# Decoder with convolution, state-space layer and two gated feed-forward layers

A Trainium2 kernel in Tile, and a series of changes to it. Each change is traced through the code, then its result is given.

The kernel keeps activations as blocks of 128 features by 1088 columns in the 32 slots of the tag `big`, and sends intermediate results through DRAM tiles. The dense layers' matrix products run on TensorE with operands split into a high and a low part; the feed-forward layers use Strassen's seven products, with sums formed on VectorE and GpSimd. `ffn_down` takes the products in the order 2, 4, 6, 1, 3, 5, 7, collects banks into `xr`, adds squares into `ss` for the next norm, and runs product 7 as two sweeps of 272 columns. Chunk generators (`step_scales`, `finish`) turn the sums of squares into scales and, for the last layer, into `yT`. Semaphores come from recorded tile accesses, so what the author must balance is the slot count of each tag and the place in the code of each access.

## The inputs

The reference program's inputs, by name, type and shape:

~~~text
x_prompt: float32 [1, 1024, 1024]
x_sample: float32 [8, 8, 1024]
cache_conv: float32 [1, 8, 30, 1024]
state_ssm_re: float32 [1, 8, 64, 64]
state_ssm_im: float32 [1, 8, 64, 64]
norm_mix: float32 [2, 1024]
norm_ffn: float32 [2, 1024]
norm_final: float32 [1024]
conv_w_pw1: float32 [1, 1024, 2048]
conv_b_pw1: float32 [1, 2048]
conv_w_dw: float32 [1, 31, 1024]
conv_b_dw: float32 [1, 1024]
conv_ln_g: float32 [1, 1024]
conv_ln_b: float32 [1, 1024]
conv_w_pw2: float32 [1, 1024, 1024]
ssm_lam_re: float32 [1, 64, 64]
ssm_lam_im: float32 [1, 64, 64]
ssm_log_dt: float32 [1, 64]
ssm_b_re: float32 [1, 64, 64, 16]
ssm_b_im: float32 [1, 64, 64, 16]
ssm_c_re: float32 [1, 64, 16, 64]
ssm_c_im: float32 [1, 64, 16, 64]
ssm_d: float32 [1, 1024]
ssm_w_glu: float32 [1, 1024, 2048]
ssm_b_glu: float32 [1, 2048]
ffn_w_gate: float32 [2, 1024, 2816]
ffn_w_up: float32 [2, 1024, 2816]
ffn_w_down: float32 [2, 2816, 1024]
~~~

## The kernel

This version passes the check below. Parts that the changes do not touch are left out, as marked.

~~~python
import math
from contextlib import ExitStack, contextmanager
import concourse.bass as bass
import concourse.tile as tile
from concourse import mybir
from concourse._compat import with_exitstack
F32 = mybir.dt.float32
F32R = mybir.dt.float32r
I32 = mybir.dt.int32
AF = mybir.ActivationFunctionType
ALU = mybir.AluOpType
P = 128
D = 1024
NFB = D // P
SEQ = 1024
NB, NS = 8, 8
L = 8
NCK = SEQ // L
NCOL = NB + NCK
NT = L * NCOL
DFF = 2816
NFF = DFF // P
W = 31
HIST = W - 1
WIN = HIST + NS
NM = 5
PADC = NM - 1
YLAG = 2
LAG = 2
G, C, PS = 64, 16, 64
GF = P // C
GU = GF // 2
NU = G // GU
TU = (0, 2)
NLV = 7
EPS = 1e-6
TB = 68
CH = ((0, 408), (408, 408), (816, 272))
HT, QT = NT // 2, NT // 4
NPR, NKP = NFF // 2, NFB // 2
K_GM0, K_GF0, K_GM1, K_GF1, K_GFIN = 0, 8, 16, 24, 32
K_B1V, K_B1G, K_BDW, K_LNG, K_LNB, K_BGV, K_BGG = 40, 48, 56, 64, 72, 80, 88
K_TAP = 96
K_DREP = K_TAP + NFB * W
K_GREP = K_DREP + G
K_MC = K_GREP + G
K_MJ = K_MC + C
K_SIG = K_MJ + L
K_KR, K_KI = K_SIG + 1, K_SIG + 2
K_ID = K_SIG + 4
K_RJ = K_ID + P
NK = K_RJ + P + L
@with_exitstack
def decoder_kernel(ctx: ExitStack, tc: tile.TileContext, A):
    nc = tc.nc
    V, S, PE, GP, SP = nc.vector, nc.scalar, nc.tensor, nc.gpsimd, nc.sync
    cpool = ctx.enter_context(tc.tile_pool(name="cpool", bufs=1))
    spool = ctx.enter_context(tc.tile_pool(name="spool", bufs=2))
    wpool = ctx.enter_context(tc.tile_pool(name="wpool", bufs=3))
    bpool = ctx.enter_context(tc.tile_pool(name="bpool", bufs=32))
    psum = ctx.enter_context(tc.tile_pool(name="psum", bufs=6, space=bass.MemoryType.PSUM))
    paux = ctx.enter_context(tc.tile_pool(name="paux", bufs=2, space=bass.MemoryType.PSUM))
    dram = ctx.enter_context(tc.tile_pool(name="dram", bufs=1, space=bass.MemoryType.DRAM))
    cst = cpool.tile([P, NK], F32, name="cst")
    ident = cst[:, K_ID : K_ID + P]
    ones = cpool.tile([P, P], F32, name="ones")
    GP.memset(ones, 1.0)
    def big(name, dt=F32):
        return bpool.tile([P, NT], dt, tag="big", name=name)
    def claim(t):
        GP.memset(t[:, :1], 0.0)
    @contextmanager
    def later(n):
        at = tc.cur_priority
        tc.cur_priority = at + n
        yield
        tc.cur_priority = at
    def col(k, i=0):
        return cst[:, k + i : k + i + 1]
    def mm_bank(name):
        return psum.tile([P, 512], F32, tag="mm", name=name)
    def aux_bank(name):
        return paux.tile([P, 512], F32, tag="aux", name=name)
    def banks(name):
        return [mm_bank(f"{name}_{i}") for i in range(3)]
    def fetch_weight(src, name):
        w = wpool.tile([P, D], F32, tag="w", name=name, bufs=3)
        SP.dma_start(w, src)
        return w, name
    def split_weight(w, name):
        wh = wpool.tile([P, D], F32R, tag="wg", name=f"{name}h", bufs=6)
        S.activation(wh, w, AF.Copy)
        wl = wpool.tile([P, D], F32R, tag="wg", name=f"{name}l", bufs=6)
        V.tensor_sub(wl, w, wh.bitcast(F32))
        return wh, wl
    def load_weight(src, name):
        return split_weight(*fetch_weight(src, name))
    def product(ps, w, wcols, x, first, last, chunks=range(len(CH))):
        wh, wl = w[0][:, wcols], w[1][:, wcols]
        for i, (a, b) in enumerate(((wh, x[0]), (wh, x[1]), (wl, x[0]))):
            for c in chunks:
                o, n = CH[c]
                PE.matmul(ps[c][:, :n], a, b[:, o : o + n], start=first and i == 0, stop=last and i == 2)
    def kcols(k):
        return slice(k * P, (k + 1) * P)
    def split_scaled(x, gain, name):
        h = big(f"{name}h", F32R)
        S.activation(h, x, AF.Copy, scale=gain)
        lo = big(f"{name}l", F32R)
        V.scalar_tensor_tensor(lo, x, gain, h.bitcast(F32), op0=ALU.mult, op1=ALU.subtract)
        return h, lo
    def split(x, name):
        h = big(f"{name}h", F32R)
        S.activation(h, x, AF.Copy)
        lo = big(f"{name}l", F32R)
        V.tensor_sub(lo, x, h.bitcast(F32))
        return h, lo
    def feature_sum(accs, o, n, scale, add, name):
# ... lines 119 to 126 left out
        s = spool.tile([TB, nb], F32, tag="st", name=f"{name}s", bufs=8)
        V.tensor_scalar(s, ps[:TB, :nb], scale, add, op0=ALU.mult, op1=ALU.add)
        return s
    def inv_sqrt(s, name, E=V, between=lambda: None):
        sh = list(s.shape)
        q, t = [spool.tile(sh, F32, tag="st", name=f"{name}{i}", bufs=8) for i in "qt"]
# ... lines 133 to 144 left out
        return q
    def diagonal(q, o, n, name, place=big, E=V):
        dg = place(f"{name}dg")
        nb = n // TB
        E.tensor_mul(
            dg[:TB, :n].rearrange("p (c t) -> p c t", t=TB),
            ident[:TB, :TB].unsqueeze(1).to_broadcast([TB, nb, TB]),
            q[:, :nb].unsqueeze(2).to_broadcast([TB, nb, TB]),
        )
        return dg
    def spread(q, out, o, n, name, place=big, at=0):
        dg = diagonal(q, o, n, name, place)
        for i, (co, cn) in enumerate(CH):
            if o <= co < o + n:
                ps = aux_bank(f"{name}p{i}")
                PE.matmul(ps[:, :cn], ones[:TB], dg[:TB, co - o : co - o + cn], start=True, stop=True)
                S.activation(out[:, co - at : co - at + cn], ps[:, :cn], AF.Copy)
    def spread_steps(q, ps, o, n, name, E):
        dg = diagonal(q, o, n, name, E=E)
        for j in range(o // NCOL, (o + n) // NCOL):
            PE.matmul(
                ps[:, :NCOL],
                cst[:TB, K_RJ + L - j : K_RJ + L - j + P],
                dg[:TB, j * NCOL - o : (j + 1) * NCOL - o],
                start=o == HT and j == o // NCOL,
                stop=o == QT and j == (o + n) // NCOL - 1,
            )
    class SquareSum:
        def __init__(self, name, piece=big, pool=lambda fb, o: False):
            self.name, self.piece, self.pool, self.k = name, piece, pool, 0
            self.acc, self.begun = None, set()
        def add(self, x, fb, o=0, n=NT):
            c = slice(o, o + n)
            E = GP if self.pool(fb, o) else V
            if self.acc is None:
                self.acc = big(f"{self.name}acc")
            acc = self.acc[:, c]
            if o not in self.begun:
                self.begun.add(o)
                S.activation(acc, x[:, c], AF.Square)
            else:
                self.k += 1
                t = self.piece(f"{self.name}sq{self.k}")
                S.activation(t[:, :n], x[:, c], AF.Square)
                E.tensor_add(acc, acc, t[:, :n])
        def inv(self, o, n, E=V):
            nm = f"{self.name}_{o}"
            return inv_sqrt(feature_sum([self.acc], o, n, 1.0 / D, EPS, nm), nm, E)
# ... lines 193 to 212 left out
    prev = cpool.tile([TB, NT // TB], F32, name="prev")
    V.tensor_copy(prev, q)
    ssm = {}
    def ssm_parameters():
# ... lines 217 to 222 left out
        def small(keep=False, w=1):
            if keep:
                n[0] += 1
                return cpool.tile(cp, F32, name=f"sk{n[0]}")
            place = next(p for p in scratch if p[1] + w <= NT // G)
            t, o = place
            place[1] = o + w
            return t[:, o * G : (o + w) * G]
# ... lines 231 to 276 left out
        zc = cpool.tile([P, NLV, G], F32, name="zc")
        zs = cpool.tile([P, NLV, G], F32, name="zs")
# ... lines 279 to 328 left out
        V.scalar_tensor_tensor(kci, cfi, col(K_KR), t1, op0=ALU.mult, op1=ALU.subtract)
        def cmul(outr, outi, xr, xi):
            V.tensor_mul(t1, xr, ar)
            V.tensor_mul(t2, xi, ai)
            V.tensor_sub(outr, t1, t2)
            V.tensor_mul(t1, xr, ai)
            V.tensor_mul(t2, xi, ar)
            V.tensor_add(outi, t1, t2)
        Ar = cpool.tile([P, G, L + 1], F32, name="Ar")
        Ai = cpool.tile([P, G, L + 1], F32, name="Ai")
# ... lines 339 to 352 left out
        ed = dram.tile([2, C, L, G, P], F32, name="edup")
        ssm.update(Ar=Ar, Ai=Ai, m8=m8, zc=zc, zs=zs, kcr=kcr, kci=kci, p8=p8, q8=q8, e=e, et=et, ed=ed)
        for nm in ("v1", "w1", "tt", "tc", "ts"):
            ssm[nm] = [dram.tile([P, D], F32, name=f"st_{nm}{fb}") for fb in range(NFB)]
    def transpose_powers():
        e, et = ssm["e"], ssm["et"]
        for b in range(2):
            ps = aux_bank(f"et{b}")
            for j in range(4):
                jj = b * 4 + j
                PE.transpose(ps[:, j * P : (j + 1) * P], e[:, jj * P : (jj + 1) * P], ident)
            S.activation(et[:, b * 512 : (b + 1) * 512], ps, AF.Copy)
    def replicate_powers(c0, n):
        et, ed = ssm["et"], ssm["ed"]
        for c in range(c0, c0 + n):
            for r in range(2):
                S.dma_start(
                    ed[r, c].rearrange("j g h -> g j h"),
                    et[r * G : (r + 1) * G, : L * P].rearrange("g (j h) -> g j h", h=P),
                )
    def ssm_tables(pool, u):
# ... lines 374 to 377 left out
        def buf():
            n[0] += 1
            if pool is None:
                return big(f"b{u}_{n[0]}")[:, :576]
            return pool.tile([P, 576], F32, tag="b", name=f"b{u}_{n[0]}", bufs=5)
        def keep(t, kind):
            SP.dma_start(ssm[kind][fb][:, half * 512 : (half + 1) * 512], t[:, :512])
# ... lines 385 to 402 left out
        else:
            bc = pool.tile([P, 5, GU, C], F32, tag="bc", name=f"bc{u}", bufs=1)
            xb = pool.tile([P, 3, GU, C], F32, tag="xb", name=f"xb{u}", bufs=1)
# ... lines 406 to 470 left out
    ASUM = {
# ... lines 472 to 479 left out
    BSUM = {
# ... lines 481 to 488 left out
    def operand(out, n, spec, get, E, temp):
        x = get(spec[0])
        if len(spec) > 1:
            t = temp()
            (E.tensor_add if spec[2] > 0 else E.tensor_sub)(t, x, get(spec[1]))
            x = t
        S.activation(out[:, :n], x, AF.Copy)
        V.tensor_sub(out[:, n : 2 * n], x, out[:, :n].bitcast(F32))
    def halfprod(ps, a, ac, an, b, first, last, subs=(0, 1), at=0):
        for i, (ah, bh) in enumerate(((0, 0), (0, 1), (1, 0))):
            for s in subs:
                bo = bh * HT + s * QT
                mm = PE.matmul(
                    ps[s - at][:, :QT],
                    a[:, ah * an + ac : ah * an + ac + P],
                    b[:, bo : bo + QT],
                    start=first and i == 0,
                    stop=last and i == 2,
                )
        return mm
    xd = [[dram.tile([P, NT], F32, name=f"xd{i}_{fb}") for fb in range(NFB)] for i in range(2)]
    td = [[dram.tile([P, 2, NT], F32, name=f"td{i}_{q}") for q in range(NPR)] for i in range(2)]
    class Mixed:
        def __init__(self, layer, gain, name, scale, pool):
            self.layer, self.gain, self.name, self.scale, self.pool = layer, gain, name, scale, pool
            self.k, self.xs, self.b, self.ratio = 0, [], {}, None
            self.ss = SquareSum(name, self.temp, lambda fb, o: fb < NFB - 2)
        def temp(self, nm=""):
            self.k += 1
            return self.pool.tile([P, HT], F32, tag="tmp", name=f"{self.name}t{self.k}", bufs=2)
        def feed(self, fb):
            x = xt[fb]
            SP.dma_start(xd[self.layer][fb], x)
            t = x if fb < NFB - 2 else big(f"{self.name}xs{fb}")
            squares = lambda: [self.ss.add(x, fb, o, HT) for o in (0, HT)]
            if t is x:
                squares()
            V.scalar_tensor_tensor(t, x, col(self.gain, fb), self.scale, op0=ALU.mult, op1=ALU.mult)
            self.xs.append(t)
            if fb % 2 and fb < NFB - 1:
                self.combine(4, fb // 2)
            if t is not x:
                squares()
        def combine(self, i, p):
            def get(w):
                return self.xs[2 * p + int(w[0]) - 1][:, (int(w[1]) - 1) * HT : int(w[1]) * HT]
            self.b[i, p] = big(f"{self.name}b{i}_{p}", F32R)
            operand(self.b[i, p], HT, BSUM[i], get, V if p == NKP - 1 or p % 2 and i != 4 else GP, self.temp)
        def some(self, i):
            for p in range(NKP):
                if (i, p) not in self.b:
                    self.combine(i, p)
        def before(self, i):
            if i == 4:
                self.some(4)
                self.some(2)
        def after(self, i, last):
# ... lines 546 to 548 left out
            elif i == 2:
                with tc.issue_after(self.sums_after.ins):
                    q = self.ss.inv(0, NT)
                t = spool.tile([TB, NT // TB], F32, tag="st", name=f"{self.name}ratio", bufs=8)
# ... lines 553 to 561 left out
    def ffn_up(layer, name, mixed, tp, extra=None):
        comb = mixed.b
        shares = {
            4: (("21", 1, 1, 0), ("11", 1, 1, 0)),
            2: (("21", 1, 0, 1), ("22", -1, 1, 0)),
            3: (("12", 1, 1, 0), ("22", 1, 0, 0)),
            5: (("12", 1, 0, 1), ("11", -1, 0, 0)),
            1: (("22", 1, 0, 0), ("11", 1, 0, 0)),
            6: (("22", 1, 0, 1),),
            7: (("11", 1, 0, 1),),
        }
        def seven(kind, q, c, done, first=False):
            raw = {}
            nm = f"{name}{kind}{q}"
            for k, h in enumerate((("11", "22"), ("21", "12"))):
                w = wpool.tile([P, D], F32, tag="w", name=f"{nm}_{k}", bufs=3)
                SP.dma_start(w, A[kind][layer, q, :, k * D : (k + 1) * D])
                for i, b in enumerate(h):
                    raw[b] = w[:, i * 512 : (i + 1) * 512]
            for i, share in shares.items():
                g = wpool.tile([P, D], F32R, tag="wg", name=f"{nm}a{i}", bufs=6)
                operand(g, 512, ASUM[i], raw.get, GP, lambda: tp.tile([P, 512], F32, tag="ws", name=f"{nm}s{i}", bufs=2))
                ps = [mm_bank(f"{nm}m{i}_{s}") for s in range(2)]
                if first:
                    mixed.before(i)
                for p in range(NKP):
                    mm = halfprod(ps, g, p * P, 512, comb[i, p], p == 0, p == NKP - 1)
                if first:
                    mixed.after(i, mm)
                for w, sign, begin, last in share:
                    for s in range(2):
                        t, m = c[w][:, s * QT : (s + 1) * QT], ps[s][:, :QT]
                        if begin:
                            S.activation(t, m, AF.Copy, scale=float(sign))
                        else:
                            (V.tensor_add if sign > 0 else V.tensor_sub)(t, t, m)
                    if last:
                        done(w)
        for q in range(NPR):
            t0, t1 = big(f"{name}t{q}_0"), big(f"{name}t{q}_1")
            c = {"11": t0[:, :HT], "12": t0[:, HT:], "21": t1[:, :HT], "22": t1[:, HT:]}
            def gated(w):
                o = (int(w[1]) - 1) * HT
                r = mixed.ratio[:, o : o + HT]
                GP.tensor_mul(c[w], c[w], r)
                S.activation(c[w], c[w], AF.Silu)
                GP.tensor_mul(c[w], c[w], r)
            seven("gate", q, c, gated, q == 0)
            if extra is not None:
                extra(2 * q)
            t = big(f"{name}u{q}")
            u = {"21": t[:, :HT], "12": t[:, HT:]}
            u.update({w: mixed.temp() for w in ("11", "22")})
            def product(w):
                (V if w[0] == "1" else GP).tensor_mul(c[w], c[w], u[w])
            seven("up", q, u, product)
            SP.dma_start(td[layer][q][:, 0], t0)
            SP.dma_start(td[layer][q][:, 1], t1)
            if extra is not None:
                extra(2 * q + 1)
    def ffn_down(layer, name, on_chunk, on_block, before_last, tp):
        order = (2, 4, 6, 1, 3, 5, 7)
        into = {
            4: (("21", 1), ("11", 1)),
# ... lines 626 to 632 left out
        NJ = NFB // 2
        kept = {}
        def raw(side, w, p, i):
            pp = p // 2
            key = (side, w, pp, i if side == "b" and w in ("12", "21") else 0)
            n = 512 if side == "a" else HT
            if key not in kept:
                t = kept[key] = big(f"{name}{side}{w}_{pp}_{i}")
                m = min(2, NPR - 2 * pp)
                if side == "a":
                    k = ("11", "22", "21", "12").index(w)
                    SP.dma_start(
                        t[:, : m * n].rearrange("p (t c) -> p t c", t=m),
                        A["down"][layer, k, 2 * pp : 2 * pp + m].rearrange("t p c -> p t c"),
                    )
                else:
                    for e in range(m):
                        par, o = int(w[0]) - 1, (int(w[1]) - 1) * HT
                        SP.dma_start(t[:, e * n : (e + 1) * n], td[layer][2 * pp + e][:, par, o : o + HT])
            return kept[key][:, (p % 2) * n : (p % 2 + 1) * n]
        def operands(i, p):
            last = i == order[-1]
            if last and p > 2:
                ga = big(f"{name}da{i}_{p}", F32R)
            else:
                ga = wpool.tile([P, D], F32R, tag="wg", name=f"{name}da{i}_{p}", bufs=6)
            if last and p < NPR - 3:
                gb = big(f"{name}db{i}_{p}", F32R)
            else:
                gb = tp.tile([P, NT], F32R, tag="bg", name=f"{name}db{i}_{p}", bufs=3)
            nm = f"{name}d{i}_{p}"
            operand(
                ga, 512, ASUM[i], lambda w: raw("a", w, p, i), GP,
                lambda: tp.tile([P, 512], F32, tag="ws", name=f"{nm}s", bufs=2),
            )
            operand(
                gb, HT, BSUM[i], lambda w: raw("b", w, p, i), GP if last and p % 2 else V,
                lambda: tp.tile([P, HT], F32, tag="bs", name=f"{nm}t", bufs=2),
            )
            return ga, gb
        def quarter(j, w):
            o = (int(w[1]) - 1) * HT
            return xr[2 * j + int(w[0]) - 1][:, o : o + HT]
        def collect(i, j, bank, s):
            for w, sign in into[i]:
                c = quarter(j, w)[:, s * QT : (s + 1) * QT]
                (V.tensor_add if sign > 0 else V.tensor_sub)(c, c, bank[:, :QT])
        def piece(nm):
            return tp.tile([P, HT], F32, tag="bs", name=nm, bufs=2)
        ss = SquareSum(f"{name}n", piece, lambda fb, o: o >= HT or fb % 2)
        def done(j, w, o=None, n=HT):
            fb = 2 * j + int(w[0]) - 1
            o = (int(w[1]) - 1) * HT if o is None else o
            if on_block is not None:
                on_block(fb, o, n)
            return fb, o
        xr, early, begun = [], [], {}
        for i in order[:-1]:
            ps = []
            for j in range(NJ):
                bank = mm_bank if j < 3 else aux_bank
                ps.append([bank(f"{name}d{i}_{j}_{s}") for s in range(2)])
            groups = [(0, 1)] + [(p,) for p in range(2, NPR - 2)] + [(NPR - 2, NPR - 1)]
            for g in groups:
                ops = begun.pop(i) if i in begun else [operands(i, p) for p in g]
                for j in range(NJ):
                    for p, (ga, gb) in zip(g, ops):
                        halfprod(ps[j], ga, j * P, 512, gb, p == 0, p == NPR - 1)
                if i == order[-2] and g[0] >= 5:
                    early.append(operands(order[-1], len(early)))
                if i == order[-2] and g[0] == 2:
                    for j in range(NJ):
                        ss.add(xr[2 * j + 1], 2 * j + 1, HT, HT)
            if not xr:
                for fb in range(NFB):
                    xr.append(big(f"{name}xr{fb}"))
                    SP.dma_start(xr[fb], xd[layer][fb])
                xt[:] = xr
            k = order[order.index(i) + 1]
            if k != order[-1]:
                begun[k] = [operands(k, p) for p in groups[0]]
            for j in range(NJ):
                for s in range(2):
                    collect(i, j, ps[j][s], s)
                if i == 4:
                    done(j, "21")
                if i == 3:
                    done(j, "22")
                if i == 5:
                    fb, o = done(j, "12")
                    ss.add(xr[fb], fb, o, HT)
        for j in range(NJ):
            for s in range(2):
                ss.add(xr[2 * j + 1], 2 * j + 1, s * QT, QT)
        if before_last is not None:
            before_last()
        i = order[-1]
        ops = early
        gens = []
        def follow(k, mm):
            with tc.issue_after(mm.ins):
                next(gens[k], None)
        def begin(o, mm):
            gens.append(on_chunk(ss, o, QT))
            follow(-1, mm)
        def outputs(k):
            for _ in gens[k]:
                pass
        bank = [mm_bank(f"{name}d{i}_{j}_0") for j in range(NJ)]
        for p in range(NPR):
            if p >= len(ops):
                ops.append(operands(i, p))
            for j in range(NJ):
                mm = halfprod([bank[j]], ops[p][0], j * P, 512, ops[p][1], p == 0, p == NPR - 1, (0,))
            if p in (5, 6):
                begin(HT + (p - 5) * QT, mm)
        follow(0, mm)
        follow(1, mm)
        squares = [big(f"{name}sq_{s}") for s in range(2)]
        def end(j, s):
            collect(i, j, bank[j], s)
            ss.piece = lambda nm: squares[s][:, j * QT : (j + 1) * QT]
            fb, o = done(j, "11", s * QT, QT)
            ss.add(xr[fb], fb, o, QT)
        for j in range(NJ):
            end(j, 0)
        bank = [mm_bank(f"{name}d{i}_{j}_1") for j in range(NJ)]
        for j in range(NJ):
            for p in range(NPR):
                mm = halfprod([bank[j]], ops[p][0], j * P, 512, ops[p][1], p == 0, p == NPR - 1, (1,), 1)
            if j < NJ - 1:
                end(j, 1)
            if j == 0:
                begin(0, mm)
            if j == 1:
                follow(2, mm)
                outputs(0)
                outputs(1)
        end(NJ - 1, 1)
        begin(QT, mm)
        outputs(2)
        outputs(3)
    yt = []
    with tc.tile_pool(name="conv", bufs=2) as cv:
        def pointwise(fb):
            if fb == 0:
                wv, wg = first_w
            else:
                wv = load_weight(A["pw1"][fb], f"pv{fb}")
                wg = load_weight(A["pw1"][NFB + fb], f"pg{fb}")
            pv, pg = banks(f"pv{fb}"), banks(f"pg{fb}")
            if fb == 0:
                for k in range(NFB):
                    product(pv, wv, kcols(k), xn[k], k == 0, k == NFB - 1)
                    product(pg, wg, kcols(k), xn[k], k == 0, k == NFB - 1)
            else:
                for p, w in ((pv, wv), (pg, wg)):
                    for k in range(NFB):
                        product(p, w, kcols(k), xn[k], k == 0, k == NFB - 1)
            v, sg = big(f"v{fb}"), big(f"sg{fb}")
            for p, (o, n) in zip(pv, CH):
                V.tensor_mul(v[:, o : o + n], p[:, :n], rs[:, o : o + n])
            for p, (o, n) in zip(pg, CH):
                V.tensor_mul(sg[:, o : o + n], p[:, :n], rs[:, o : o + n])
            S.activation(sg, sg, AF.Sigmoid, bias=col(K_B1G, fb))
            V.scalar_tensor_tensor(v, v, col(K_B1V, fb), sg, op0=ALU.add, op1=ALU.mult)
            return v
        def toeplitz(wr, fb, q):
            shp = [P, 2 * NM, C, L]
            t = cv.tile(shp, F32, tag="tz", name=f"tz{fb}_{q}", bufs=3)
            (V if fb >= NFB - 2 and q % 2 else GP).tensor_mul(
                t,
                wr[:, q * 2 * NM : (q + 1) * 2 * NM].unsqueeze(2).to_broadcast(shp),
                cst[:, K_MC : K_MC + C].unsqueeze(1).unsqueeze(3).to_broadcast(shp),
            )
            return t
        def relayout(fb, v):
            f0 = slice(fb * P, (fb + 1) * P)
            vj = v.rearrange("p (j n) -> p j n", n=NCOL)
            vs = dram.tile([P, L, NCK], F32, name=f"vs{fb}")
            SP.dma_start(vs, vj[:, :, NB:])
            u = big(f"u{fb}")
            uv = u[:, : GF * (PADC + NCK)].rearrange("p (g n) -> p g n", g=GF)
            GP.memset(uv[:, :, :PADC], 0.0)
            SP.dma_start(uv[:, :, PADC:], vs.rearrange("(g c) j n -> (c j) g n", g=GF))
            tail = cv.tile([P, L, 4], F32, tag="tail", name=f"tail{fb}")
            V.tensor_copy(tail, vj[:, :, NCOL - 4 :])
            SP.dma_start(A["vtail"][f0], tail)
            win = cv.tile([P, NB, WIN], F32, tag="win", name=f"win{fb}")
# ... lines 822 to 825 left out
            ysm = y.rearrange("p (j n) -> p j n", n=NCOL)[:, :, :NB].rearrange("p j b -> p b j")
            V.tensor_scalar(ysm, win[:, :, 0:NS], col(K_TAP, fb * W), None, op0=ALU.mult)
            for k in range(1, W):
                V.scalar_tensor_tensor(
                    ysm, win[:, :, k : k + NS], col(K_TAP, fb * W + k), ysm, op0=ALU.mult, op1=ALU.add
                )
            wr = cv.tile([P, GF * NM, L], F32, tag="wr", name=f"wr{fb}")
            SP.dma_start(wr, A["wrep"][fb])
            return uv, wr, y
        def depthwise(fb, uv, wr, y):
            yu = big(f"yu{fb}")
            yuv = yu[:, : GF * NCK].rearrange("p (g n) -> p g n", g=GF)
            ys = dram.tile([P, L, NCK], F32, name=f"ys{fb}")
            for h in range(2):
                ps = aux_bank(f"dw{fb}_{h}")
                for g in range(GU):
                    if g % 2 == 0:
                        tz = toeplitz(wr, fb, h * 2 + g // 2)
                    for m in range(NM):
# ... lines 845 to 850 left out
                        )
                evac = S.activation(yu[:, h * 512 : (h + 1) * 512], ps, AF.Copy)
                hp = slice(h * PS, (h + 1) * PS)
                SP.dma_start(
# ... lines 855 to 887 left out
        silu = spool.tile([P, 1], F32, tag="silu", name="silu", bufs=1)
# ... lines 889 to 908 left out
    with tc.tile_pool(name="lnp", bufs=2) as lp:
        def chunk_tile(tag, name, bufs=2):
            return lp.tile([P, CH[0][1]], F32, tag=tag, name=name, bufs=bufs)
# ... lines 912 to 921 left out
        def sums(o, n):
# ... lines 923 to 931 left out
            var, sm = [lp.tile([TB, nb], F32, tag="ls", name=f"ls{o}_{i}", bufs=6) for i in range(2)]
# ... lines 933 to 935 left out
        def scales(o, n, var, sm, between):
            sq = lp.tile(list(sm.shape), F32, tag="lm", name=f"lm{o}", bufs=2)
# ... lines 938 to 948 left out
        def apply(o, n, lr, lm):
            c = slice(o, o + n)
            def low(fb):
                h, lo = yn[fb]
                V.tensor_sub(lo[:, c], yt[fb][:, c], h[:, c].bitcast(F32))
            last = [None, None]
            for fb in range(NFB):
# ... lines 956 to 964 left out
                if fb > 0:
                    low(fb - 1)
                yield
            low(NFB - 1)
        work = iter(())
        stats = [sums(o, n) for o, n in CH]
        for (o, n), st in zip(CH, stats):
            pair = scales(o, n, *st, lambda: next(work, None))
            for _ in work:
                pass
            work = apply(o, n, *pair)
        for _ in work:
            pass
    xt = []
    with ExitStack() as st:
        mix, tp, tab = [st.enter_context(tc.tile_pool(name=nm, bufs=2)) for nm in ("mix0", "up0", "tab")]
        ahead = 3
        p2w = [load_weight(A["pw2"][fb], f"pw2_{fb}") for fb in range(ahead)]
        p2p = [[None] * len(CH) for _ in range(ahead)]
        for ci in range(len(CH)):
            for fb in range(ahead):
                p2p[fb][ci] = mm_bank(f"p2_{fb}_{ci}")
            for k in range(NFB):
                for fb in range(ahead):
                    product(p2p[fb], p2w[fb], kcols(k), yn[k], k == 0, k == NFB - 1, (ci,))
            if ci == 0:
                for fb in range(NFB):
                    xt.append(big(f"xr{fb}"))
                    SP.dma_start(xt[fb], A["xT"][fb * P : (fb + 1) * P])
            for fb in range(ahead):
                o, n = CH[ci]
                V.tensor_add(xt[fb][:, o : o + n], xt[fb][:, o : o + n], p2p[fb][ci][:, :n])
        scale0 = big("scale0")
        spread(prev, scale0, 0, NT, "scale0")
        mixed = Mixed(0, K_GF0, "f0", scale0, mix)
        for fb in range(ahead):
            mixed.feed(fb)
        for fb in range(ahead, NFB):
            t = xt[fb]
            w = load_weight(A["pw2"][fb], f"pw2_{fb}")
            ps = banks(f"p2_{fb}")
# ... lines 1006 to 1009 left out
            mixed.feed(fb)
            if fb < ahead + 2:
                rotations(NFB - 2 + fb - ahead)
            if fb == ahead:
                for u in range(TU[0], TU[1]):
                    with later(1000):
                        for _ in ssm_tables(tab, u):
                            pass
        def tables(f):
            if f < NU - TU[1]:
                for _ in ssm_tables(tab, f + TU[1]):
                    pass
        ffn_up(0, "f0", mixed, tp, tables)
    stash = {}
    def load_stash(fb):
        stash[fb] = {}
        for nm in ("v1", "w1", "tt", "tc", "ts"):
            if fb >= 3 and nm in ("tc", "ts"):
                t = wpool.tile([P, D], F32, tag="wg", name=f"ld_{nm}{fb}", bufs=6)
            else:
                t = big(f"ld_{nm}{fb}")
            SP.dma_start(t[:, :D], ssm[nm][fb])
            stash[fb][nm] = t
    hs = [dram.tile([P, L, NCOL], F32, name=f"hs{fb}") for fb in range(NFB)]
    rsu = cpool.tile([P, NCOL], F32, name="rsu")
    step_ps = []
    def store_x(fb, o, n):
        js = slice(o // NCOL, (o + n) // NCOL)
        SP.dma_start(hs[fb][:, js], xt[fb][:, o : o + n].rearrange("p (j n) -> p j n", n=NCOL))
    def step_scales(ss, o, n):
        E = V if o == QT else GP
        q = ss.inv(o, n, E)
        V.tensor_copy(prev[:, o // TB : (o + n) // TB], q)
        yield
        if not step_ps:
            step_ps.append(aux_bank("steps"))
        spread_steps(q, step_ps[0], o, n, f"steps{o}", E)
    with tc.tile_pool(name="down0", bufs=2) as tp:
        ffn_down(0, "f0", step_scales, store_x, lambda: load_stash(0), tp)
    yn = []
    su = {}
    def load_u(fb):
        su[fb] = big(f"su{fb}").rearrange("p (g n) -> p g n", g=GF)
        return SP.dma_start(su[fb], hs[fb].rearrange("(g c) j n -> (c j) g n", g=GF))
    with tc.tile_pool(name="ssm", bufs=6) as sm:
        s0 = sm.tile([P, G, NB], F32, tag="s0", name="s0", bufs=1)
        pend = sm.tile([P, G, NB], F32, tag="pend", name="pend", bufs=1)
        fc = sm.tile([P, G], F32, tag="fc", name="fc", bufs=1)
        fs = sm.tile([P, G], F32, tag="fs", name="fs", bufs=1)
        def swapped(fb):
# ... lines 1060 to 1064 left out
            else:
                GP.tensor_mul(su[fb], su[fb], rsu.unsqueeze(1).to_broadcast([P, GF, NCOL]))
            st = stash[fb]
            v1 = st["v1"][:, :D].rearrange("p (g h q) -> p g h q", h=2, q=PS)
# ... lines 1069 to 1072 left out
            for i in range(2):
                S.activation(v1x[:, :, i], v1[:, :, 1 - i], AF.Copy)
                S.activation(w1s[i * PS : (i + 1) * PS, :D], w1[(1 - i) * PS : (2 - i) * PS, :D], AF.Copy)
            st.update(v1v=v1, v1x=v1x, w1s=w1s)
        halves = {}
        def state_inputs(fb, hf):
            st, uv = stash[fb], su[fb]
            pst = aux_bank(f"pq{fb}_{hf}")
            p1 = [mm_bank(f"p1_{fb}_{hf}_{pr}") for pr in range(2)]
            halves[fb, hf] = p1, pst
            for k in range(GU):
                gl = hf * GU + k
                p1v = p1[k // 2][:, : 2 * NCOL].rearrange("p (g n) -> p g n", g=2)
                PE.matmul(
                    p1v[:, k % 2], st["v1v"][:, gl].rearrange("p h q -> p (h q)"), uv[:, gl], start=True, stop=True
                )
                PE.matmul(
                    pst[:, k * NCK : (k + 1) * NCK],
                    st["v1x"][:, gl].rearrange("p h q -> p (h q)"),
                    uv[:, gl, NB:],
                    start=True,
                    stop=True,
                )
        def states(fb, hf):
# ... lines 1097 to 1103 left out
            rot, rt, cw = [sm.tile([P, 576], F32, tag="r", name=f"r{fb}_{hf}_{i}") for i in range(3)]
# ... lines 1105 to 1109 left out
            for pr in range(2):
                p1v = p1[pr][:, : 2 * NCOL].rearrange("p (g n) -> p g n", g=2)
                q = slice(pr * 2, pr * 2 + 2)
                V.tensor_mul(rotv[:, q], p1v[:, :, NB:], cosv[:, q])
                S.activation(pend[:, g0 + pr * 2 : g0 + pr * 2 + 2], p1v[:, :, :NB], AF.Copy)
            V.tensor_mul(rt[:, :512], pst, st["ts"][:, o : o + 512])
            V.tensor_add(rot[:, :512], rot[:, :512], rt[:, :512])
# ... lines 1117 to 1132 left out
            halves[fb, hf] = cwv, swv
        def outputs(fb, hf, yu):
            st, uv = stash[fb], su[fb]
            cwv, swv = halves.pop((fb, hf))
            for pr in range(2):
                py = (mm_bank if pr == 0 else aux_bank)(f"py{fb}_{hf}_{pr}")
                pyv = py[:, : 2 * NCOL].rearrange("p (g n) -> p g n", g=2)
                for i in range(2):
                    k = pr * 2 + i
                    gl = hf * GU + k
                    gc = slice(gl * P, (gl + 1) * P)
                    PE.matmul(pyv[:, i], st["tt"][:, gc], uv[:, gl], start=True, stop=False)
                    PE.matmul(pyv[:, i], st["w1"][:, gc], cwv[:, k, :NCOL], start=False, stop=False)
                    PE.matmul(pyv[:, i], st["w1s"][:, gc], swv[:, k, :NCOL], start=False, stop=True)
                gl = hf * GU + pr * 2
                S.activation(yu[:, gl * NCOL : (gl + 2) * NCOL], py[:, : 2 * NCOL], AF.Gelu_apprx_tanh)
        gs = [dram.tile([P, L, NCOL], F32, name=f"gs{fb}") for fb in range(NFB)]
        def store_y(fb, yu):
            S.dma_start(gs[fb].rearrange("(g c) i n -> (c i) g n", g=GF), yu.rearrange("p (g n) -> p g n", g=GF))
        def load_y(fb):
            y = big(f"sy{fb}")
            SP.dma_start(y.rearrange("p (j n) -> p j n", j=L), gs[fb])
            return y
        def halved(fb, y):
            h, lo = big(f"g{fb}h", F32R), big(f"g{fb}l", F32R)
            S.activation(h, y, AF.Copy)
            GP.tensor_sub(lo, y, h.bitcast(F32))
            return h, lo
# ... lines 1161 to 1171 left out
        for fb in range(NFB):
# ... lines 1173 to 1178 left out
            for hf in range(2):
# ... lines 1180 to 1182 left out
                elif fb + 1 < NFB:
                    state_inputs(fb + 1, 0)
                outputs(fb, hf, yu)
            store_y(fb, yu)
            if fb + 2 < NFB:
                swapped(fb + 2)
            if fb > 0:
                yn.append(halved(fb - 1, y))
            if fb >= YLAG:
                product(pg0, wg0, kcols(fb - YLAG), yn[fb - YLAG], fb == YLAG, False)
        yn.append(halved(NFB - 1, load_y(NFB - 1)))
        fx = sm.tile([P, G], F32, tag="fx", name="fx", bufs=1)
        for i in range(2):
# ... lines 1196 to 1198 left out
        s0x = sm.tile([P, G, NB], F32, tag="s0x", name="s0x", bufs=1)
# ... lines 1200 to 1206 left out
    with ExitStack() as st:
        mix, tp = [st.enter_context(tc.tile_pool(name=nm, bufs=2)) for nm in ("mix1", "up1")]
        xt = []
        for fb in range(NFB):
            t = big(f"xg{fb}")
            SP.dma_start(t, hs[fb].rearrange("p j n -> p (j n)"))
            xt.append(t)
            wv = load_weight(A["glu"][fb], f"gv{fb}")
            if fb == 0:
                wg, pg, done = wg0, pg0, NFB - YLAG
            else:
                wg, pg, done = load_weight(A["glu"][NFB + fb], f"gg{fb}"), banks(f"gg{fb}"), 0
            pv = banks(f"gv{fb}")
            for k in range(done):
                if fb == 0:
                    product(pv, wv, kcols(k), yn[k], k == 0, False)
                else:
                    product(pg, wg, kcols(k), yn[k], k == 0, k == NFB - 1)
            for k in range(done, NFB):
                product(pg, wg, kcols(k), yn[k], k == 0, k == NFB - 1)
            for k in range(done if fb == 0 else 0, NFB):
                product(pv, wv, kcols(k), yn[k], k == 0, k == NFB - 1)
            sg = big(f"gs_{fb}")
            for p, (o, n) in zip(pg, CH):
                S.activation(sg[:, o : o + n], p[:, :n], AF.Sigmoid, bias=col(K_BGG, fb))
            for p, (o, n) in zip(pv, CH):
                V.scalar_tensor_tensor(
                    sg[:, o : o + n], p[:, :n], col(K_BGV, fb), sg[:, o : o + n], op0=ALU.add, op1=ALU.mult
                )
            V.tensor_add(xt[fb], xt[fb], sg)
            if fb == 0:
                scale1 = big("scale1")
                spread(prev, scale1, 0, NT, "scale1")
                mixed = Mixed(1, K_GF1, "f1", scale1, mix)
            mixed.feed(fb)
        ffn_up(1, "f1", mixed, tp)
    def finish(ss, o, n):
        rs = big(f"fin{o}r")
        claim(rs)
        q = ss.inv(o, n)
        yield
        def place(nm):
            return fin.tile([P, HT], F32, tag="bs", name=nm, bufs=2)
        dg = diagonal(q, o, n, f"fin{o}", place)
        ps = aux_bank(f"fin{o}")
        PE.matmul(ps[:, :n], ones[:TB], dg[:TB, :n], start=True, stop=True)
        S.activation(rs[:, :n], ps[:, :n], AF.Copy)
        share = {HT: 4, HT + QT: 4, 0: 2}.get(o, 1)
        w = 2 if o == QT else 4
        yield
        for fb0 in range(0, NFB, w):
            y = big(f"o{fb0}_{o}")[:, : w * n].rearrange("p (f n) -> p f n", f=w)
            for k in range(w):
                fb = fb0 + k
                if fb < share:
                    S.activation(y[:, k], xt[fb][:, o : o + n], AF.Copy, scale=col(K_GFIN, fb))
                    GP.tensor_mul(y[:, k], y[:, k], rs[:, :n])
                else:
                    V.scalar_tensor_tensor(
                        y[:, k], xt[fb][:, o : o + n], col(K_GFIN, fb), rs[:, :n], op0=ALU.mult, op1=ALU.mult
                    )
            out = A["yT"][fb0 * P : (fb0 + w) * P, o : o + n].rearrange("(f p) n -> p f n", p=P)
            SP.dma_start(out, y)
            yield
    with tc.tile_pool(name="down1", bufs=2) as fin:
        ffn_down(1, "f1", finish, None, None, fin)
_OUT = {
    "yT": (D, NT),
# ... lines 1275 to 1279 left out
def _layout(i):
# ... lines 1281 to 1286 left out
    def blocks(w):
        k, n = w.shape
        return w.reshape(k // P, P, n // P, P).transpose(2, 1, 0, 3).reshape(n // P, P, k)
# ... lines 1290 to 1293 left out
    def paired(w):
        w = w.reshape(-1, 2, P, w.shape[1] // (2 * P), 2, P)
        return [w[:, k, :, :, m] for m, k in quarters]
    def up(w):
        return np.stack([q.transpose(2, 1, 0, 3) for q in paired(w)], axis=2).reshape(NPR, P, 4 * NKP * P)
    a["gate"] = np.stack([up(w) for w in i["ffn_w_gate"]])
    a["up"] = np.stack([up(w) for w in i["ffn_w_up"]])
    a["down"] = np.stack([np.stack(paired(w)).reshape(4, NPR, P, D // 2) for w in i["ffn_w_down"]])
    def feat(v):
        return v.reshape(-1, P).T
    wdw = i["conv_w_dw"][0]
    cst = np.zeros((P, NK), f32)
    for k, v in (
# ... lines 1307 to 1309 left out
        (K_GF1, i["norm_ffn"][1]),
        (K_GFIN, i["norm_final"]),
        (K_B1V, i["conv_b_pw1"][0]),
        (K_BDW, i["conv_b_dw"][0]),
# ... lines 1314 to 1320 left out
    def per_channel(v):
        return np.repeat(v.reshape(G, C).T, L, axis=0)
# ... lines 1323 to 1340 left out
    def states(v):
        return np.concatenate([v.T, v.T], axis=0)
# ... lines 1343 to 1366 left out
def kernel(**inputs):
# ... lines 1368 to 1375 left out
    for k, v in arrays.items():
        aps[k] = nc.dram_tensor(f"in_{k}", v.shape, _mybir.dt.from_np(v.dtype), kind="ExternalInput").ap()
    for k, shape in _OUT.items():
        aps[k] = nc.dram_tensor(f"out_{k}", shape, F32, kind="ExternalOutput").ap()
# ... lines 1380 to 1385 left out
~~~

## The check

Each version is built for the chip and then run in the instruction-level simulator with its race detector on. The run must end, and the outputs must be finite and agree with the reference within bounds. A version can fail by a data race (a PSUM bank conflict among them), a semaphore race, a deadlock, NaN or inf, wrong values, a read of memory that it has not written, or a refusal by the build. The simulator fills memory that was never written with NaN and refuses most reads of bytes that still belong to an earlier tile. Tile gives a tile its slot at its first write; tiles of one tag take their slots in the order in which the code first writes them, while other ready work may be reordered; a deadlock over slots is found when the kernel is built.

## Change 1, to the kernel above

~~~diff
--- before.py
+++ after.py
@@ -652,7 +652,7 @@
             return kept[key][:, (p % 2) * n : (p % 2 + 1) * n]
         def operands(i, p):
             last = i == order[-1]
-            if last and p > 2:
+            if last and p < NPR - 6:
                 ga = big(f"{name}da{i}_{p}", F32R)
             else:
                 ga = wpool.tile([P, D], F32R, tag="wg", name=f"{name}da{i}_{p}", bufs=6)
@@ -666,7 +666,7 @@
                 lambda: tp.tile([P, 512], F32, tag="ws", name=f"{nm}s", bufs=2),
             )
             operand(
-                gb, HT, BSUM[i], lambda w: raw("b", w, p, i), GP if last and p % 2 else V,
+                gb, HT, BSUM[i], lambda w: raw("b", w, p, i), V,
                 lambda: tp.tile([P, HT], F32, tag="bs", name=f"{nm}t", bufs=2),
             )
             return ga, gb
@@ -686,7 +686,7 @@
             if on_block is not None:
                 on_block(fb, o, n)
             return fb, o
-        xr, early, begun = [], [], {}
+        xr, early = [], []
         for i in order[:-1]:
             ps = []
             for j in range(NJ):
@@ -694,30 +694,25 @@
                 ps.append([bank(f"{name}d{i}_{j}_{s}") for s in range(2)])
             groups = [(0, 1)] + [(p,) for p in range(2, NPR - 2)] + [(NPR - 2, NPR - 1)]
             for g in groups:
-                ops = begun.pop(i) if i in begun else [operands(i, p) for p in g]
+                ops = [operands(i, p) for p in g]
                 for j in range(NJ):
                     for p, (ga, gb) in zip(g, ops):
                         halfprod(ps[j], ga, j * P, 512, gb, p == 0, p == NPR - 1)
                 if i == order[-2] and g[0] >= 5:
                     early.append(operands(order[-1], len(early)))
-                if i == order[-2] and g[0] == 2:
-                    for j in range(NJ):
-                        ss.add(xr[2 * j + 1], 2 * j + 1, HT, HT)
             if not xr:
                 for fb in range(NFB):
                     xr.append(big(f"{name}xr{fb}"))
                     SP.dma_start(xr[fb], xd[layer][fb])
                 xt[:] = xr
-            k = order[order.index(i) + 1]
-            if k != order[-1]:
-                begun[k] = [operands(k, p) for p in groups[0]]
             for j in range(NJ):
                 for s in range(2):
                     collect(i, j, ps[j][s], s)
                 if i == 4:
                     done(j, "21")
                 if i == 3:
-                    done(j, "22")
+                    fb, o = done(j, "22")
+                    ss.add(xr[fb], fb, o, HT)
                 if i == 5:
                     fb, o = done(j, "12")
                     ss.add(xr[fb], fb, o, HT)
@@ -746,12 +741,10 @@
                 mm = halfprod([bank[j]], ops[p][0], j * P, 512, ops[p][1], p == 0, p == NPR - 1, (0,))
             if p in (5, 6):
                 begin(HT + (p - 5) * QT, mm)
-        follow(0, mm)
-        follow(1, mm)
-        squares = [big(f"{name}sq_{s}") for s in range(2)]
+            if p in (8, 9):
+                follow(p - 8, mm)
         def end(j, s):
             collect(i, j, bank[j], s)
-            ss.piece = lambda nm: squares[s][:, j * QT : (j + 1) * QT]
             fb, o = done(j, "11", s * QT, QT)
             ss.add(xr[fb], fb, o, QT)
         for j in range(NJ):
@@ -764,13 +757,14 @@
                 end(j, 1)
             if j == 0:
                 begin(0, mm)
+                outputs(0)
             if j == 1:
                 follow(2, mm)
-                outputs(0)
                 outputs(1)
+            if j == 2:
+                outputs(2)
         end(NJ - 1, 1)
         begin(QT, mm)
-        outputs(2)
         outputs(3)
     yt = []
     with tc.tile_pool(name="conv", bufs=2) as cv:
@@ -1241,8 +1235,6 @@
             mixed.feed(fb)
         ffn_up(1, "f1", mixed, tp)
     def finish(ss, o, n):
-        rs = big(f"fin{o}r")
-        claim(rs)
         q = ss.inv(o, n)
         yield
         def place(nm):
@@ -1250,6 +1242,7 @@
         dg = diagonal(q, o, n, f"fin{o}", place)
         ps = aux_bank(f"fin{o}")
         PE.matmul(ps[:, :n], ones[:TB], dg[:TB, :n], start=True, stop=True)
+        rs = place(f"fin{o}r")
         S.activation(rs[:, :n], ps[:, :n], AF.Copy)
         share = {HT: 4, HT + QT: 4, 0: 2}.get(o, 1)
         w = 2 if o == QT else 4
@@ -1259,7 +1252,9 @@
             for k in range(w):
                 fb = fb0 + k
                 if fb < share:
-                    S.activation(y[:, k], xt[fb][:, o : o + n], AF.Copy, scale=col(K_GFIN, fb))
+                    tc.keep_in_program_order(
+                        S.activation(y[:, k], xt[fb][:, o : o + n], AF.Copy, scale=col(K_GFIN, fb))
+                    )
                     GP.tensor_mul(y[:, k], y[:, k], rs[:, :n])
                 else:
                     V.scalar_tensor_tensor(
~~~

This rewrites `ffn_down`'s operand placement, prefetch, squares and output schedule, moves `rs` in `finish` from `big` to the two-slot `bs` tag, and keeps its scaling activations in program order. Two things are to be checked: whether the last product's `ga` tiles from `p = 5` can all stay in `wg` through the second sweep, and whether `bs` can serve later temporaries and square pieces while unfinished generators hold `rs`.

`if last and p < NPR - 6:` sends `ga` for `p` 0 to 4 to `big`, since `NPR` is 11. `p` 5 to 10 make six tiles of `wg`, which has `bufs=6`, and nothing after them asks for `wg` before the second sweep ends. That place holds.

`finish` takes `place` from `fin`, the pool `ffn_down` calls `tp`, so both share two `bs` slots. `follow(p - 8, mm)` at `p` 8 and 9 writes `rs` for chunks 544 and 816 and fills both. Then `operands(i, 10)` needs a `bs` temporary, because Strassen's product 7 adds two blocks on its b side; the pieces of `end(j, 0)` queue behind it.

Each `rs` is freed only after reads in `outputs`, among them `GP.tensor_mul(y[:, k], y[:, k], rs[:, :n])`, which needs its scaling activation. `tc.keep_in_program_order` holds that activation behind the `S.activation(out[:, :n], x, AF.Copy)` reading `p = 10`'s temporary. The temporary waits for `rs`, and `rs` for the temporary. Lacking `p = 10`, the first sweep's four `mm` banks never close, so the second sweep starves too.

Verdict: it deadlocks.

Result: the version deadlocked.

~~~text
DeadlockException: Deadlock detected!
Tile f1d7_2_1_24790 (needed by I-24923, InstMatmult from kernel.py::501) is waiting for a slot of tag 'mm' of pool 'psum' (bufs=6); all of that tag's slots are held by f1d7_0_0_24518, f1d7_0_1_24788, f1d7_1_0_24519, f1d7_1_1_24789, f1d7_2_0_24520, f1d7_3_0_24521.
Tile f1d7_10t_24756 (needed by I-24757, InstTensorTensor from kernel.py::493) is waiting for a slot of tag 'bs' of pool 'down1' (bufs=2); all of that tag's slots are held by fin544r_24718, fin816r_24746.
If the tiles on a line above must be live at the same time, raise bufs= for their tag or give some of them another tag.
  line 1375, in kernel: with _tile.TileContext(nc, schedule_with_timeline_sim=True) as tc:
~~~

## Change 2, to the kernel above

~~~diff
--- before.py
+++ after.py
@@ -698,11 +698,6 @@
                 for j in range(NJ):
                     for p, (ga, gb) in zip(g, ops):
                         halfprod(ps[j], ga, j * P, 512, gb, p == 0, p == NPR - 1)
-                if i == order[-2] and g[0] >= 5:
-                    early.append(operands(order[-1], len(early)))
-                if i == order[-2] and g[0] == 2:
-                    for j in range(NJ):
-                        ss.add(xr[2 * j + 1], 2 * j + 1, HT, HT)
             if not xr:
                 for fb in range(NFB):
                     xr.append(big(f"{name}xr{fb}"))
~~~

This removes from `ffn_down` the early building of the last product's operands during the product before it, and the `ss.add` loop that stood beside it. Two things are to be checked: whether the `wg`, `bg` and `big` slots can hold all the last product's operands when its own loop builds them, and whether each block's second-half squares enter `ss` exactly once before `on_chunk` uses them.

`ops = early` now starts empty, and `if p >= len(ops):` builds all eleven operands in the last product's own loop. For the last product `operands` places by `p` alone: three `ga` in `wg` of six, three `gb` in `bg` of three, and 8 + 8 tiles in `big`. With layer 0's four even `xr`, `acc` and five stash tiles, `big` ends the sweep there at 26 of 32, the raw tiles having been released as operands were formed. The slots hold.

Four groups of squares must reach `ss`. Even blocks' second halves enter after product 5 by `fb, o = done(j, "12")`. Odd blocks' first halves enter in the loop before `before_last`, and even first halves in `end`. Odd blocks' second halves entered only through the removed `ss.add(xr[2 * j + 1], 2 * j + 1, HT, HT)`; `done(j, "22")` adds nothing.

For columns 544 to 1087 `acc` therefore sums four blocks of eight, while `inv` still multiplies by `1.0 / D`. The mean square is too small and the inverse root too large. `step_scales` carries it into the state-space layer and `finish` into `yT`, so the values are wrong.

Verdict: it gives wrong values.

Result: the version gave wrong values.

~~~text
output 0 (1, 1024, 1024): relative error 3.436e-01 (under 2e-2 is asked for); farthest at (0, 614, 493): 49.23664093017578 for 26.23225975036621
output 1 (8, 8, 1024): relative error 3.387e-01 (under 2e-2 is asked for); farthest at (5, 4, 534): -45.84602737426758 for -27.225685119628906
output 2 (1, 1, 30, 1024): relative error 5.236e-07 (under 2e-2 is asked for); farthest at (0, 0, 27, 373): 1.6212949752807617 for 1.6212979555130005
output 3 (1, 8, 30, 1024): relative error 2.861e-07 (under 2e-2 is asked for); farthest at (0, 5, 23, 439): -1.536213755607605 for -1.5362168550491333
output 4 (1, 1, 64, 64): relative error 3.870e-01 (under 2e-2 is asked for); farthest at (0, 0, 4, 5): -0.20035019516944885 for -0.13736426830291748
[cut]
~~~

## Change 3, to the kernel above

~~~diff
--- before.py
+++ after.py
@@ -650,13 +650,12 @@
                         par, o = int(w[0]) - 1, (int(w[1]) - 1) * HT
                         SP.dma_start(t[:, e * n : (e + 1) * n], td[layer][2 * pp + e][:, par, o : o + HT])
             return kept[key][:, (p % 2) * n : (p % 2 + 1) * n]
-        def operands(i, p):
-            last = i == order[-1]
-            if last and p > 2:
+        def operands(i, p, ahead=False):
+            if ahead and p >= 6:
                 ga = big(f"{name}da{i}_{p}", F32R)
             else:
                 ga = wpool.tile([P, D], F32R, tag="wg", name=f"{name}da{i}_{p}", bufs=6)
-            if last and p < NPR - 3:
+            if ahead and p >= 3:
                 gb = big(f"{name}db{i}_{p}", F32R)
             else:
                 gb = tp.tile([P, NT], F32R, tag="bg", name=f"{name}db{i}_{p}", bufs=3)
@@ -666,7 +665,7 @@
                 lambda: tp.tile([P, 512], F32, tag="ws", name=f"{nm}s", bufs=2),
             )
             operand(
-                gb, HT, BSUM[i], lambda w: raw("b", w, p, i), GP if last and p % 2 else V,
+                gb, HT, BSUM[i], lambda w: raw("b", w, p, i), V,
                 lambda: tp.tile([P, HT], F32, tag="bs", name=f"{nm}t", bufs=2),
             )
             return ga, gb
@@ -679,14 +678,14 @@
                 (V.tensor_add if sign > 0 else V.tensor_sub)(c, c, bank[:, :QT])
         def piece(nm):
             return tp.tile([P, HT], F32, tag="bs", name=nm, bufs=2)
-        ss = SquareSum(f"{name}n", piece, lambda fb, o: o >= HT or fb % 2)
+        ss = SquareSum(f"{name}n", piece)
         def done(j, w, o=None, n=HT):
             fb = 2 * j + int(w[0]) - 1
             o = (int(w[1]) - 1) * HT if o is None else o
             if on_block is not None:
                 on_block(fb, o, n)
             return fb, o
-        xr, early, begun = [], [], {}
+        xr = []
         for i in order[:-1]:
             ps = []
             for j in range(NJ):
@@ -694,30 +693,23 @@
                 ps.append([bank(f"{name}d{i}_{j}_{s}") for s in range(2)])
             groups = [(0, 1)] + [(p,) for p in range(2, NPR - 2)] + [(NPR - 2, NPR - 1)]
             for g in groups:
-                ops = begun.pop(i) if i in begun else [operands(i, p) for p in g]
+                ops = [operands(i, p) for p in g]
                 for j in range(NJ):
                     for p, (ga, gb) in zip(g, ops):
                         halfprod(ps[j], ga, j * P, 512, gb, p == 0, p == NPR - 1)
-                if i == order[-2] and g[0] >= 5:
-                    early.append(operands(order[-1], len(early)))
-                if i == order[-2] and g[0] == 2:
-                    for j in range(NJ):
-                        ss.add(xr[2 * j + 1], 2 * j + 1, HT, HT)
             if not xr:
                 for fb in range(NFB):
                     xr.append(big(f"{name}xr{fb}"))
                     SP.dma_start(xr[fb], xd[layer][fb])
                 xt[:] = xr
-            k = order[order.index(i) + 1]
-            if k != order[-1]:
-                begun[k] = [operands(k, p) for p in groups[0]]
             for j in range(NJ):
                 for s in range(2):
                     collect(i, j, ps[j][s], s)
                 if i == 4:
                     done(j, "21")
                 if i == 3:
-                    done(j, "22")
+                    fb, o = done(j, "22")
+                    ss.add(xr[fb], fb, o, HT)
                 if i == 5:
                     fb, o = done(j, "12")
                     ss.add(xr[fb], fb, o, HT)
@@ -727,51 +719,34 @@
         if before_last is not None:
             before_last()
         i = order[-1]
-        ops = early
-        gens = []
-        def follow(k, mm):
-            with tc.issue_after(mm.ins):
-                next(gens[k], None)
-        def begin(o, mm):
-            gens.append(on_chunk(ss, o, QT))
-            follow(-1, mm)
-        def outputs(k):
-            for _ in gens[k]:
+        after = iter(())
+        ops = []
+        def chunk(o):
+            nonlocal after
+            before, after = after, on_chunk(ss, o, QT)
+            for _ in before:
                 pass
-        bank = [mm_bank(f"{name}d{i}_{j}_0") for j in range(NJ)]
-        for p in range(NPR):
-            if p >= len(ops):
-                ops.append(operands(i, p))
+        chunk(HT)
+        chunk(HT + QT)
+        for s in range(2):
+            bank = [mm_bank(f"{name}d{i}_{j}_{s}") for j in range(NJ)]
+            if s == 0:
+                for p in range(NPR):
+                    ops.append(operands(i, p, True))
+                    for j in range(NJ):
+                        halfprod([bank[j]], ops[p][0], j * P, 512, ops[p][1], p == 0, p == NPR - 1, (s,), s)
+                    next(after, None)
             for j in range(NJ):
-                mm = halfprod([bank[j]], ops[p][0], j * P, 512, ops[p][1], p == 0, p == NPR - 1, (0,))
-            if p in (5, 6):
-                begin(HT + (p - 5) * QT, mm)
-        follow(0, mm)
-        follow(1, mm)
-        squares = [big(f"{name}sq_{s}") for s in range(2)]
-        def end(j, s):
-            collect(i, j, bank[j], s)
-            ss.piece = lambda nm: squares[s][:, j * QT : (j + 1) * QT]
-            fb, o = done(j, "11", s * QT, QT)
-            ss.add(xr[fb], fb, o, QT)
-        for j in range(NJ):
-            end(j, 0)
-        bank = [mm_bank(f"{name}d{i}_{j}_1") for j in range(NJ)]
-        for j in range(NJ):
-            for p in range(NPR):
-                mm = halfprod([bank[j]], ops[p][0], j * P, 512, ops[p][1], p == 0, p == NPR - 1, (1,), 1)
-            if j < NJ - 1:
-                end(j, 1)
-            if j == 0:
-                begin(0, mm)
-            if j == 1:
-                follow(2, mm)
-                outputs(0)
-                outputs(1)
-        end(NJ - 1, 1)
-        begin(QT, mm)
-        outputs(2)
-        outputs(3)
+                if s == 1:
+                    for p in range(NPR):
+                        halfprod([bank[j]], ops[p][0], j * P, 512, ops[p][1], p == 0, p == NPR - 1, (s,), s)
+                    next(after, None)
+                collect(i, j, bank[j], s)
+                fb, o = done(j, "11", s * QT, QT)
+                ss.add(xr[fb], fb, o, QT)
+            chunk(s * QT)
+        for _ in after:
+            pass
     yt = []
     with tc.tile_pool(name="conv", bufs=2) as cv:
         def pointwise(fb):
@@ -1041,6 +1016,7 @@
         q = ss.inv(o, n, E)
         V.tensor_copy(prev[:, o // TB : (o + n) // TB], q)
         yield
+        yield
         if not step_ps:
             step_ps.append(aux_bank("steps"))
         spread_steps(q, step_ps[0], o, n, f"steps{o}", E)
@@ -1241,8 +1217,6 @@
             mixed.feed(fb)
         ffn_up(1, "f1", mixed, tp)
     def finish(ss, o, n):
-        rs = big(f"fin{o}r")
-        claim(rs)
         q = ss.inv(o, n)
         yield
         def place(nm):
~~~

This replaces the prefetch and explicitly placed generators in `ffn_down` with a `chunk` helper, re-places the last product's operands, and drops the `rs` allocation and `claim` from `finish`. Two things are to be checked: whether `wg`, `bg` and `big` can hold those operands through both sweeps, and whether the `rs` that `finish` uses is a tile validly holding its slot for every chunk, leaving enough `big` slots.

`ahead and p >= 6` puts five `ga` in `big` and leaves six in `wg`, which has `bufs=6`. `ahead and p >= 3` puts eight `gb` in `big` and leaves three in `bg`, which has `bufs=3`. Both small tags are filled exactly, and 13 operands with eight `xr` and `acc` make 22 in `big`.

`finish` no longer assigns `rs`, yet still runs `S.activation(rs[:, :n], ps[:, :n], AF.Copy)`. Python resolves the name to the `rs` of `decoder_kernel`, which `pointwise` reads over all 1088 columns; its allocation is in lines left out, and blocks of that size belong to `big`. Its last access moves from the convolution to the final chunk of layer 1, so it keeps one slot throughout.

Layer 0's `ffn_up` meets this first. `mixed.b` holds 7 x 4 = 28 tiles read at every `q`, `mixed.ratio` one, and `t0` and `t1` two; with `rs` that is 32. `t = big(f"{name}u{q}")` needs a 33rd. `t0` and `t1` leave only after products that read it are stored, the 29 after the last `q`, and `rs` after `finish`. Every holder waits on the tile that waits: a deadlock.

Verdict: it deadlocks.

Result: the version deadlocked.

~~~text
DeadlockException: Deadlock detected!
Tile f0u0_4834 (needed by I-4870, InstActivation from kernel.py::595) is waiting for a slot of tag 'big' of pool 'bpool' (bufs=32); all of that tag's slots are held by f0b1_0_4579, f0b1_1_4629, f0b1_2_4644, f0b1_3_4659, f0b2_0_4394, f0b2_1_4397, f0b2_2_4400, f0b2_3_4403, f0b3_0_4430, f0b3_1_4435, f0b3_2_4440, f0b3_3_4445, f0b4_0_3703, f0b4_1_3808, f0b4_2_4187, f0b4_3_4389, f0b5_0_4531, f0b5_1_4534, f0b5_2_4537, f0b5_3_4540, f0b6_0_4584, f0b6_1_4634, f0b6_2_4649, f0b6_3_4664, f0b7_0_4589, f0b7_1_4639, f0b7_2_4654, f0b7_3_4669, f0r_4519, f0t0_0_4378, f0t0_1_4379, rs_193.
[cut]
~~~

## Change 4, to the kernel above

~~~diff
--- before.py
+++ after.py
@@ -708,16 +708,14 @@
                     xr.append(big(f"{name}xr{fb}"))
                     SP.dma_start(xr[fb], xd[layer][fb])
                 xt[:] = xr
-            k = order[order.index(i) + 1]
-            if k != order[-1]:
-                begun[k] = [operands(k, p) for p in groups[0]]
             for j in range(NJ):
                 for s in range(2):
                     collect(i, j, ps[j][s], s)
                 if i == 4:
                     done(j, "21")
                 if i == 3:
-                    done(j, "22")
+                    fb, o = done(j, "22")
+                    ss.add(xr[fb], fb, o, HT)
                 if i == 5:
                     fb, o = done(j, "12")
                     ss.add(xr[fb], fb, o, HT)
~~~

This stops `ffn_down` from building the next product's first operands ahead of the collects, and adds an `ss.add` of the finished "22" quarter after product 3. Two things are to be checked: whether each product's first group still gets its operands and their slots with `begun` never filled, and whether each odd block's second half is squared into `ss` exactly once.

`begun` stays `{}`, so `ops = begun.pop(i) if i in begun else [operands(i, p) for p in g]` always takes its second branch. The group `(0, 1)` builds two `ga` in `wg` of six and two `gb` in `bg` of three, immediately before the `halfprod` calls that read them. A later `p` gets its slot once an earlier operand's products are done, and those wait on nothing later. This place holds; only the overlap with the collects goes.

After product 3 the new `ss.add(xr[fb], fb, o, HT)` follows `done(j, "22")`, with `fb = 2 * j + 1` and `o = 544`. The loop under `if i == order[-2] and g[0] == 2:` is still there, and in product 5 it calls `ss.add(xr[2 * j + 1], 2 * j + 1, HT, HT)`: the same four blocks and the same columns. `SquareSum.add` remembers only `o`, not the block, so it adds again.

For columns 544 to 1087 `acc` thus receives twelve block squares in place of eight, while `inv` scales by `1.0 / D`. The mean square is too large and the inverse root too small, in `prev` after layer 0 and in `yT`. The values are wrong.

Verdict: it gives wrong values.

Result: the version gave wrong values.

~~~text
output 0 (1, 1024, 1024): relative error 1.461e-01 (under 2e-2 is asked for); farthest at (0, 774, 9): 27.529817581176758 for 37.188045501708984
output 1 (8, 8, 1024): relative error 1.452e-01 (under 2e-2 is asked for); farthest at (3, 4, 330): 21.265945434570312 for 28.81967544555664
output 2 (1, 1, 30, 1024): relative error 5.236e-07 (under 2e-2 is asked for); farthest at (0, 0, 27, 373): 1.6212949752807617 for 1.6212979555130005
output 3 (1, 8, 30, 1024): relative error 2.861e-07 (under 2e-2 is asked for); farthest at (0, 5, 23, 439): -1.536213755607605 for -1.5362168550491333
output 4 (1, 1, 64, 64): relative error 1.632e-01 (under 2e-2 is asked for); farthest at (0, 0, 4, 5): -0.11112049967050552 for -0.13736426830291748
[cut]
~~~

## Change 5, to the kernel above

~~~diff
--- before.py
+++ after.py
@@ -666,7 +666,7 @@
                 lambda: tp.tile([P, 512], F32, tag="ws", name=f"{nm}s", bufs=2),
             )
             operand(
-                gb, HT, BSUM[i], lambda w: raw("b", w, p, i), GP if last and p % 2 else V,
+                gb, HT, BSUM[i], lambda w: raw("b", w, p, i), V,
                 lambda: tp.tile([P, HT], F32, tag="bs", name=f"{nm}t", bufs=2),
             )
             return ga, gb
@@ -686,7 +686,7 @@
             if on_block is not None:
                 on_block(fb, o, n)
             return fb, o
-        xr, early, begun = [], [], {}
+        xr, early = [], []
         for i in order[:-1]:
             ps = []
             for j in range(NJ):
@@ -694,23 +694,17 @@
                 ps.append([bank(f"{name}d{i}_{j}_{s}") for s in range(2)])
             groups = [(0, 1)] + [(p,) for p in range(2, NPR - 2)] + [(NPR - 2, NPR - 1)]
             for g in groups:
-                ops = begun.pop(i) if i in begun else [operands(i, p) for p in g]
+                ops = [operands(i, p) for p in g]
                 for j in range(NJ):
                     for p, (ga, gb) in zip(g, ops):
                         halfprod(ps[j], ga, j * P, 512, gb, p == 0, p == NPR - 1)
                 if i == order[-2] and g[0] >= 5:
                     early.append(operands(order[-1], len(early)))
-                if i == order[-2] and g[0] == 2:
-                    for j in range(NJ):
-                        ss.add(xr[2 * j + 1], 2 * j + 1, HT, HT)
             if not xr:
                 for fb in range(NFB):
                     xr.append(big(f"{name}xr{fb}"))
                     SP.dma_start(xr[fb], xd[layer][fb])
                 xt[:] = xr
-            k = order[order.index(i) + 1]
-            if k != order[-1]:
-                begun[k] = [operands(k, p) for p in groups[0]]
             for j in range(NJ):
                 for s in range(2):
                     collect(i, j, ps[j][s], s)
@@ -746,12 +740,10 @@
                 mm = halfprod([bank[j]], ops[p][0], j * P, 512, ops[p][1], p == 0, p == NPR - 1, (0,))
             if p in (5, 6):
                 begin(HT + (p - 5) * QT, mm)
-        follow(0, mm)
-        follow(1, mm)
-        squares = [big(f"{name}sq_{s}") for s in range(2)]
+            if p in (8, 9):
+                follow(p - 8, mm)
         def end(j, s):
             collect(i, j, bank[j], s)
-            ss.piece = lambda nm: squares[s][:, j * QT : (j + 1) * QT]
             fb, o = done(j, "11", s * QT, QT)
             ss.add(xr[fb], fb, o, QT)
         for j in range(NJ):
@@ -764,13 +756,14 @@
                 end(j, 1)
             if j == 0:
                 begin(0, mm)
+                outputs(0)
             if j == 1:
                 follow(2, mm)
-                outputs(0)
                 outputs(1)
+            if j == 2:
+                outputs(2)
         end(NJ - 1, 1)
         begin(QT, mm)
-        outputs(2)
         outputs(3)
     yt = []
     with tc.tile_pool(name="conv", bufs=2) as cv:
@@ -1241,8 +1234,6 @@
             mixed.feed(fb)
         ffn_up(1, "f1", mixed, tp)
     def finish(ss, o, n):
-        rs = big(f"fin{o}r")
-        claim(rs)
         q = ss.inv(o, n)
         yield
         def place(nm):
@@ -1250,6 +1241,7 @@
         dg = diagonal(q, o, n, f"fin{o}", place)
         ps = aux_bank(f"fin{o}")
         PE.matmul(ps[:, :n], ones[:TB], dg[:TB, :n], start=True, stop=True)
+        rs = place(f"fin{o}r")
         S.activation(rs[:, :n], ps[:, :n], AF.Copy)
         share = {HT: 4, HT + QT: 4, 0: 2}.get(o, 1)
         w = 2 if o == QT else 4
@@ -1259,7 +1251,9 @@
             for k in range(w):
                 fb = fb0 + k
                 if fb < share:
-                    S.activation(y[:, k], xt[fb][:, o : o + n], AF.Copy, scale=col(K_GFIN, fb))
+                    tc.keep_in_program_order(
+                        S.activation(y[:, k], xt[fb][:, o : o + n], AF.Copy, scale=col(K_GFIN, fb))
+                    )
                     GP.tensor_mul(y[:, k], y[:, k], rs[:, :n])
                 else:
                     V.scalar_tensor_tensor(
~~~

This drops the `begun` prefetch and the `ss.add` loop in product 5, reschedules the output generators, and takes square pieces and `finish`'s `rs` from the `bs` tag. Two things are to be checked: whether two `bs` slots suffice for operand temporaries, pieces and `dg` while generators hold `rs`, and whether every block's second-half squares enter `ss` exactly once before `ss.inv` reads them.

`finish` allocates through `fin`, the pool `ffn_down` receives as `tp`, so `dg`, `rs`, operand temporaries and square pieces share two `bs` slots. `follow(p - 8, mm)` at `p` 8 and 9 writes `rs` for chunks 544 and 816; both slots are then full. `p = 10` comes next, and Strassen's product 7 adds two blocks on its b side, so `operands` needs a third.

Each `rs` is read last in `outputs`, where `GP.tensor_mul(y[:, k], y[:, k], rs[:, :n])` needs a scaling activation that `tc.keep_in_program_order` keeps behind `p = 10`'s `S.activation(out[:, :n], x, AF.Copy)`. That activation reads the temporary without a slot, and the circle closes. The four first-sweep `mm` banks, lacking `p = 10`, stay held, and the second sweep finds only two of six.

Odd blocks' second halves were squared only in the removed `ss.add` loop, and `done(j, "22")` adds none. Columns 544 to 1087 would sum four blocks of eight, a second fault. The deadlock is met first, since it is found when the kernel is built, before any value exists.

Verdict: it deadlocks.

Result: the version deadlocked.

~~~text
DeadlockException: Deadlock detected!
Tile f1d7_2_1_24766 (needed by I-24899, InstMatmult from kernel.py::501) is waiting for a slot of tag 'mm' of pool 'psum' (bufs=6); all of that tag's slots are held by f1d7_0_0_24494, f1d7_0_1_24764, f1d7_1_0_24495, f1d7_1_1_24765, f1d7_2_0_24496, f1d7_3_0_24497.
Tile f1d7_10t_24732 (needed by I-24733, InstTensorTensor from kernel.py::493) is waiting for a slot of tag 'bs' of pool 'down1' (bufs=2); all of that tag's slots are held by fin544r_24694, fin816r_24722.
If the tiles on a line above must be live at the same time, raise bufs= for their tag or give some of them another tag.
  line 1374, in kernel: with _tile.TileContext(nc, schedule_with_timeline_sim=True) as tc:
~~~
